# A change to a kernel

A Trainium2 kernel in Tile. Each change is traced through the code before it is run; then its result is given, and at the end why.

## The inputs

From the reference program:

~~~python
D_MODEL = 2048
BATCH = 1
SEQ = 512
DEPTH = 1
HEAD_DIM = 128
N_MIX_HEADS = D_MODEL // HEAD_DIM
A_HEADS = N_MIX_HEADS // 4
B_HEADS = (N_MIX_HEADS - A_HEADS) // 2
C_HEADS = N_MIX_HEADS - A_HEADS - B_HEADS
A_DK = HEAD_DIM
A_DV = HEAD_DIM
A_W = A_HEADS * A_DK
B_W = B_HEADS * HEAD_DIM
C_W = C_HEADS * HEAD_DIM
MIX_W = A_W + B_W + C_W
IN_SPLITS = [A_W, A_W, A_W, A_W, B_W, B_W, B_W, B_HEADS, C_W, C_W, C_W]
IN_COLS = sum(IN_SPLITS)
A_CHUNK = 64
B_Q_BLOCK = 128
C_BLOCK = 256
C_TOPK = 3
C_Q_BLOCK = 64
D_FF = 5632
CONV_W = 3
PLE_DIM = 256
EPS = 1e-6
TINY = 1e-30
NEG = -1e30
kernel_name = "hymba_style_hgrn2_fox_moba_hybrid"
_drawn_inputs = setup_inputs
def setup_inputs(seed: int = 0) -> dict:
    key = jax.random.key(seed)
    ks = jax.random.split(key, 21)
    f32 = jnp.float32
    def nrm(k, shape, scale):
        return jax.random.normal(k, shape, f32) * scale
    return {
        "x": nrm(ks[0], (BATCH, SEQ, D_MODEL), 1.0),
        "p": nrm(ks[1], (DEPTH, BATCH, SEQ, PLE_DIM), 1.0),
        "attn_norm": 1.0 + nrm(ks[2], (DEPTH, D_MODEL), 0.02),
        "w_in": nrm(ks[3], (DEPTH, D_MODEL, IN_COLS), D_MODEL ** -0.5),
        "fox_bf": nrm(ks[4], (DEPTH, B_HEADS), 0.1),
        "lb_logits": nrm(ks[5], (DEPTH, A_W), 0.1),
        "hgrn_onorm": 1.0 + nrm(ks[6], (DEPTH, A_DV), 0.02),
        "fox_qnorm": 1.0 + nrm(ks[7], (DEPTH, HEAD_DIM), 0.02),
        "fox_knorm": 1.0 + nrm(ks[8], (DEPTH, HEAD_DIM), 0.02),
        "moba_qnorm": 1.0 + nrm(ks[9], (DEPTH, HEAD_DIM), 0.02),
        "moba_knorm": 1.0 + nrm(ks[10], (DEPTH, HEAD_DIM), 0.02),
        "w_out": nrm(ks[11], (DEPTH, MIX_W, D_MODEL), MIX_W ** -0.5),
        "ffn_norm": 1.0 + nrm(ks[12], (DEPTH, D_MODEL), 0.02),
        "w_gate": nrm(ks[13], (DEPTH, D_MODEL, D_FF), D_MODEL ** -0.5),
        "w_up": nrm(ks[14], (DEPTH, D_MODEL, D_FF), D_MODEL ** -0.5),
        "conv_w": nrm(ks[15], (DEPTH, CONV_W, D_FF), CONV_W ** -0.5),
        "conv_b": nrm(ks[16], (DEPTH, D_FF), 0.01),
        "w_down": nrm(ks[17], (DEPTH, D_FF, D_MODEL), D_FF ** -0.5),
        "ple_norm": 1.0 + nrm(ks[18], (DEPTH, D_MODEL), 0.02),
        "w_ple_gate": nrm(ks[19], (DEPTH, D_MODEL, D_MODEL), D_MODEL ** -0.5),
        "w_ple_proj": nrm(ks[20], (DEPTH, PLE_DIM, D_MODEL), PLE_DIM ** -0.5),
    }
def setup_inputs(seed=0):
    import zlib
    import numpy as np
    out = dict(_drawn_inputs(seed))
    spreads = {}
    factors = {'attn_norm': 4.015,
     'fox_bf': 4.382,
     'hgrn_onorm': 8.0,
     'fox_qnorm': 8.0,
     'fox_knorm': 8.0,
     'moba_qnorm': 8.0,
     'moba_knorm': 8.0,
     'ffn_norm': 11.855,
     'conv_b': 32.2,
     'ple_norm': 200.0,
     'p': 8.0,
     'w_ple_gate': 8.0,
     'w_ple_proj': 8.0}
    for name, (base, spread) in spreads.items():
        noise = np.random.default_rng([zlib.crc32(name.encode()), seed]).standard_normal(out[name].shape)
        drawn = base * np.exp(spread * noise) if base else spread * noise
        out[name] = __import__('jax').numpy.asarray(drawn.astype(out[name].dtype))
    for name, factor in factors.items():
        out[name] = (out[name] * factor).astype(out[name].dtype)
    return out
~~~

## The kernel

This version passes the check below. Parts that the changes do not touch are left out, as marked.

~~~python
import math
from contextlib import ExitStack
import concourse.bass as bass
import concourse.tile as tile
from concourse import mybir
from concourse._compat import with_exitstack
from concourse.masks import make_identity
F32 = mybir.dt.float32
F32R = mybir.dt.float32r
I32 = mybir.dt.int32
AF = mybir.ActivationFunctionType
ALU = mybir.AluOpType
AX = mybir.AxisListType
P = 128
T = 512
NT = T // P
D = 2048
KT = D // P
NB = 512
A_H, B_H, C_H = 4, 6, 6
D_FF = 5632
NJ = D_FF // NB
PLE = 256
EPS = 1e-6
TINY = 1e-30
NEG = -1e30
QSCALE = 128 ** -0.5
AQ, AFC, AI, AG = 0, 512, 1024, 1536
BQ, BK, BV, BF_ = 2048, 2816, 3584, 4352
# ... lines 30 to 42 stand in the diff
    ctx: ExitStack,
    tc: tile.TileContext,
    x, p, attn_norm, w_in, fox_bf, lb_logits, hgrn_onorm, fox_qnorm, fox_knorm,
    moba_qnorm, moba_knorm, w_out, ffn_norm, w_gate, w_up, conv_w, conv_b, w_down,
    ple_norm, w_ple_gate, w_ple_proj, out,
):
    nc = tc.nc
    PE, ACT, DVE, POOL, SP = nc.tensor, nc.scalar, nc.vector, nc.gpsimd, nc.sync
    x, p, out = x[0], p[0, 0], out[0]
# ... lines 52 to 65 stand in the diff
        return f"{s}_{uid[0]}"
    def page(s="pg", dt=F32):
        return pages.tile([P, NB], dt, tag="pg", name=name(s))
    def small(s="sm"):
        return spool.tile([P, 16], F32, tag="sm", name=name(s))
    def const(shape, s, dt=F32):
        return cpool.tile(shape, dt, tag=s, name=s)
    def mbank():
        return mpsum.tile([P, NB], F32, tag="m", name=name("m"))
    ident = const([P, P], "ident")
    make_identity(nc, ident)
    ones = const([P, P], "ones")
    POOL.memset(ones, 1.0)
    neghalf = const([P, 16], "neghalf")
    POOL.memset(neghalf, -0.5)
    warm = const([P, 1], "warm")
    def rsqrt(y, a, n):
        t = small("nt")
        POOL.tensor_tensor(y[:, :n], a[:, :n], neghalf[:, :n], op=ALU.pow)
        POOL.tensor_tensor(t[:, :n], y[:, :n], y[:, :n], op=ALU.mult)
        POOL.tensor_tensor(t[:, :n], t[:, :n], a[:, :n], op=ALU.mult)
        POOL.tensor_scalar(t[:, :n], t[:, :n], -0.5, 1.5, op0=ALU.mult, op1=ALU.add)
        POOL.tensor_tensor(y[:, :n], y[:, :n], t[:, :n], op=ALU.mult)
    groups = []
    bg = []
    later = []
    def tick():
        for g in list(bg):
            try:
                next(g)
            except StopIteration:
                bg.remove(g)
    def after(gen):
        def g():
            yield
            yield from gen
        bg.append(g())
    def drain(*gens):
        for g in gens:
            while g in bg:
                try:
                    next(g)
# ... lines 108 to 197 stand in the diff
            tick()
    def rows_to_columns(parts, t):
        n = sum(r for _, r in parts)
        raw = page("rows")
        POOL.memset(raw[:, :P], 0.0)
        o = 0
        for ap, r in parts:
            SP.dma_start(raw[o : o + r, :P], ap)
            o += r
        for _ in range(10):
            yield
        ps = mbank()
        PE.transpose(ps[:, :P], raw[:, :P], ident)
        yield
        DVE.tensor_copy(t, ps[:, :n])
        yield
    def rows(ap, r):
        return ap.rearrange("o (r c) -> (o r) c", c=P) if r > 1 else ap
    xp = [[None] * 4 for _ in range(4)]
    xk = [None] * 4
    def load_xk(kt):
        xk[kt] = page("x").rearrange("p (t c) -> p t c", t=4)
        SP.dma_start(xk[kt], x[:, kt * P : kt * P + P].rearrange("(t p) c -> p t c", p=P))
    def load_x(c):
        for t in range(NT):
            xp[t][c] = page("x")
            SP.dma_start(xp[t][c], x[t * P : t * P + P, c * NB : c * NB + NB])
    g_attn = const([P, KT], "g_attn")
    gains = const([P, 41], "gains")
    def load_g_attn():
        load_xk(0)
        raw = page("ga")
# ... lines 230 to 232 left out
        ps = mbank()
# ... lines 234 to 247 left out
    g_ffn, g_ple, lbl = gains[:, 0:KT], gains[:, KT : 2 * KT], gains[:, 32:36]
    g_on, g_fq, g_fk, g_mq, g_mk = (gains[:, 36 + i : 37 + i] for i in range(5))
    state = {}
    class Act:
        def __init__(self, gain):
            self.gain = gain
            self.h, self.l = [None] * KT, [None] * KT
            self.ss = const([P, 4, 7], name("ss"))
            POOL.memset(self.ss, 0.0)
            self.rstd = const([P, 4], name("rstd"))
            self.rb = None
            self.done = 0
            self.stats = 0
        def get(self, kt):
            return self.h[kt], self.l[kt]
        def turn(self, kt, src):
            c, o = kt // 4, (kt % 4) * P
            ps = mbank()
            for t in range(NT):
                s = src[t][c][:, o : o + P] if c or src is not xp else xk[kt][:, t, :]
                PE.transpose(ps[:, t * P : t * P + P], s, ident)
            self.h[kt], self.l[kt] = page("ah", F32R), page("al", F32R)
            gk = self.gain[:, kt : kt + 1]
            ACT.activation(self.h[kt], ps, AF.Copy, scale=gk)
            DVE.scalar_tensor_tensor(
                self.l[kt], ps, gk, self.h[kt].bitcast(F32), op0=ALU.mult, op1=ALU.subtract
            )
            self.done += 1
        def stat(self, t, c, src):
            junk = page("junk")
            ACT.activation(junk, src[t][c], AF.Square, accum_out=self.ss[:, t, 3 + c : 4 + c])
        def finish(self):
            a = small("a")
            DVE.tensor_reduce(a[:, :4], self.ss, axis=AX.X, op=ALU.add)
            POOL.tensor_scalar(a[:, :4], a[:, :4], 1.0 / D, EPS, op0=ALU.mult, op1=ALU.add)
            rsqrt(self.rstd, a, 4)
            self.stats = 1
        def broadcast(self):
            dg = page("dg")
            for t in range(NT):
                DVE.tensor_scalar(dg[:, t * P : t * P + P], ident, self.rstd[:, t : t + 1], None, op0=ALU.mult)
            yield
            yield
# ... lines 291 to 297 stand in the diff
            for t in range(NT):
                self.stat(t, c, src)
                yield
        def turn_gen(self, src, c):
            yield
            for k in range(4):
                self.turn(4 * c + k, src)
                yield
        def finish_gen(self, rb):
            self.finish()
            yield
            if rb:
                yield from self.broadcast()
                yield
    aT, cT, eT = Act(g_attn), Act(g_ffn), Act(g_ple)
    def need_turned(act):
        def need(kts):
            while act.done <= kts[-1]:
                assert bg
                tick()
        return need
    lb, oml = const([P, A_H], "lb"), const([P, A_H], "oml")
    def lower_bounds():
# ... lines 321 to 323 left out
        DVE.tensor_tensor(e[:, :n], lbl, m[:, :n], op=ALU.subtract)
# ... lines 325 to 333 left out
    def level_masks():
        for h in (1, 2, 4, 8, 16, 32, 64):
            nb = 64 // h
# ... lines 337 to 347 left out
            key = len(lvl) % 2
            if key == 0:
                state["mi"] = pages.tile([P, NB], I32, tag="pg", name=name("mi"))
# ... lines 351 to 359 left out
        DVE.tensor_tensor(a_q[b], ps, aT.rb, op=ALU.mult)
# ... lines 361 to 363 left out
        DVE.tensor_tensor(z, ps, aT.rb, op=ALU.mult)
        ACT.activation(f, z, AF.Sigmoid)
        ACT.activation(k, z, AF.Sigmoid, scale=-1.0)
        DVE.tensor_scalar(f, f, oml[:, b : b + 1], lb[:, b : b + 1], op0=ALU.mult, op1=ALU.add)
        DVE.tensor_scalar(f, f, TINY, None, op0=ALU.max)
# ... lines 369 to 376 left out
    def hgrn(heads):
        for h in heads:
# ... lines 379 to 450 left out
            sq, st, rs = page("asq"), small("ast"), small("ars")
# ... lines 452 to 472 left out
    units = [
        dict(heads=[("C", 0), ("C", 1), ("B", 4), ("B", 5)]),
        dict(heads=[("B", 0), ("B", 1), ("B", 2), ("B", 3)]),
        dict(heads=[("C", 2), ("C", 3), ("C", 4), ("C", 5)]),
# ... lines 477 to 479 left out
        for kind, i in heads:
# ... lines 481 to 497 left out
        ACT.activation(a, a, AF.Exp, scale=-1.0)
        ACT.activation(a, a, AF.Ln, bias=1.0)
        DVE.tensor_scalar(m, z, 0.0, None, op0=ALU.min)
# ... lines 501 to 513 left out
        ps = mbank()
# ... lines 515 to 522 left out
        ps = mbank()
# ... lines 524 to 531 left out
        POOL.iota(di, pattern=[[1, NB]], base=-(NB - P), channel_multiplier=-1)
# ... lines 533 to 538 left out
    def evac_qk(u, key):
        def evac(b, ps):
            t = page("nat")
            ACT.copy(t, ps)
            u.setdefault(key, [None] * 4)[b] = t
            if b == 3:
                g = prep(u, key)
                u["prep" + key] = g
                bg.append(g)
        return evac
    def evac_v(u, lo, n, gates=False, last=True):
        def evac(b, ps):
            v = u.setdefault("v", [None] * 4)
            if v[b] is None:
                v[b] = (page("vh", F32R), page("vl", F32R))
            r = aT.rstd[:, b : b + 1]
            vh, vl = (t[:, lo : lo + n] for t in v[b])
            ACT.activation(vh, ps[:, :n], AF.Copy, scale=r)
            DVE.scalar_tensor_tensor(vl, ps[:, :n], r, vh.bitcast(F32), op0=ALU.mult, op1=ALU.subtract)
            if gates:
                DVE.scalar_tensor_tensor(
                    fox["z"][:, b, :], ps[:, n : n + B_H], aT.rstd[:, b : b + 1], fox["bf"],
                    op0=ALU.mult, op1=ALU.add,
                )
            if b == 3:
                if gates:
                    bg.append(fox_gates())
                if last:
                    u["vdone"] = True
        return evac
    def prep(u, key):
        nat = u[key]
        heads = u["heads"]
        st, c = small("qst"), small("qc")
# ... lines 573 to 579 left out
        rb = aT.rstd.unsqueeze(2).to_broadcast([P, 4, 4])
# ... lines 581 to 585 left out
        POOL.tensor_tensor(cv, cv, rb, op=ALU.mult)
# ... lines 587 to 596 left out
        for h in range(4):
# ... lines 598 to 602 left out
            kind = heads[h][0]
# ... lines 604 to 620 left out
    def attention(u):
        heads = u["heads"]
        tiles = [(h, i) for h in range(4) for i in range(NT)]
        S, Pt, Tp, pts, hv, pvs = {}, {}, {}, {}, {}, {}
        sums, parts = {}, {}
        def setup(h):
            kind, idx = heads[h]
# ... lines 628 to 637 left out
        def split(h):
            parts[h] = []
            for t in (u["qT"][h], u["kT"][h]):
                th, tl = page("th", F32R), page("tl", F32R)
                ACT.copy(th, t)
                DVE.tensor_tensor(tl, t, th.bitcast(F32), op=ALU.subtract)
                parts[h] += [th, tl]
        def gate(h):
            kind, idx = heads[h]
# ... lines 647 to 655 left out
        def bias(n):
            h, i = tiles[n]
            kind, idx = heads[h]
# ... lines 659 to 666 left out
            else:
                sl = 2.0 ** (-8.0 * (idx + 1) / C_H)
# ... lines 669 to 710 left out
        def turned(n):
# ... lines 712 to 715 left out
            src = Tp.pop(n)[:, : (i + 1) * P].rearrange("p (j t) -> p j t", t=P)
            ACT.copy(ph, src)
            DVE.tensor_tensor(pl, src, ph.bitcast(F32), op=ALU.subtract)
        def pv(h):
# ... lines 720 to 723 left out
            for j in range(NT):
                o = pvs[h][:, j * P :]
                vh, vl = (t[:, h * P : h * P + P] for t in u["v"][j])
# ... lines 727 to 729 left out
        def finish(h):
            kind, idx = heads[h]
            kt = (A_H if kind == "B" else A_H + B_H) + idx
# ... lines 733 to 743 left out
        for n in range(len(tiles) + 3):
# ... lines 745 to 760 left out
            if n < len(tiles):
# ... lines 762 to 764 left out
                if i == 3 and h < 3:
                    split(h + 1)
            if n >= 5 and (n - 5) % 4 == 0:
                yield from pv((n - 5) // 4)
            yield
    def split_mix(kts):
        for kt in kts:
            mixh[kt], mixl[kt] = page("mh", F32R), page("ml", F32R)
            ACT.copy(mixh[kt], mix[kt])
            DVE.tensor_tensor(mixl[kt], mix[kt], mixh[kt].bitcast(F32), op=ALU.subtract)
            mix[kt] = None
            yield
    hp = [[None] * 4 for _ in range(4)]
    def load_h(c):
        for t in range(NT):
            hp[t][c] = page("h")
            SP.dma_start(hp[t][c], x[t * P : t * P + P, c * NB : c * NB + NB])
            yield
    def evac_o1(c):
        def evac(b, ps):
            DVE.tensor_tensor(hp[b][c], ps, hp[b][c], op=ALU.add)
        return evac
    def evac_o2(c):
# ... lines 788 to 796 stand in the diff
            yield from act.finish_gen(rb)
    conv = {}
    gg = {}
    hid = {}
    def conv_constants():
        r = lambda ap: ap.rearrange("o (r c) -> (o r) c", c=P)
        n = D_FF // P
        conv["w01"], conv["w2b"] = const([P, 2 * n], "cw01"), const([P, 2 * n], "cw2b")
        yield from rows_to_columns([(r(conv_w[0][0:1]), n), (r(conv_w[0][1:2]), n)], conv["w01"])
        yield
        yield from rows_to_columns([(r(conv_w[0][2:3]), n), (r(conv_b), n)], conv["w2b"])
        yield
    def conv_col(k, ct):
        n = D_FF // P
# ... lines 811 to 855 stand in the diff
        pt = [page("p") for _ in range(2)]
        for t in range(NT):
            SP.dma_start(pt[t // 2][:, (t % 2) * PLE : (t % 2) * PLE + PLE], p[t * P : t * P + P, :])
        yield
        yield
        for k in range(2):
            ps = mbank()
            for t in range(NT):
                o = (t % 2) * PLE + k * P
                PE.transpose(ps[:, t * P : t * P + P], pt[t // 2][:, o : o + P], ident)
            ph[k], pl[k] = page("ph", F32R), page("pl", F32R)
# ... lines 867 to 877 stand in the diff
            m = NB // 2 if (b, c) == (3, 3) else NB
            for o in range(0, NB, m):
                s, sg = slice(o, o + m), page("sg")
                ACT.activation(sg[:, s], ps[:, s], AF.Sigmoid, scale=eT.rstd[:, b : b + 1])
                DVE.tensor_tensor(sg[:, s], sg[:, s], q[:, s], op=ALU.mult)
                DVE.tensor_tensor(sg[:, s], sg[:, s], hp[b][c][:, s], op=ALU.add)
                SP.dma_start(out[b * P : b * P + P, c * NB + o : c * NB + o + m], sg[:, s])
        return evac
    allk = list(range(KT))
    krow = lambda kt: kt * P
    need_a = need_turned(aT)
    def once(fn):
        done = []
        def need(kts):
            if not done:
                done.append(1)
                fn()
        return need
    first = [[0], [1], [2], [3], [4, 5], [6, 7], [8, 9, 10, 11], [12, 13, 14, 15]]
    groups.append(Group(2, w_in, krow, [(AI, NB)], aT.get, allk, evac_ai, need=need_a, kgs=first))
    groups.append(Group(1, w_in, krow, [(AQ, NB)], aT.get, allk, evac_aq))
    groups.append(Group(1, w_in, krow, [(AFC, NB)], aT.get, allk, evac_af))
    def evac_ag_last(b, ps):
        evac_ag(b, ps)
        if b == 3:
            state["ag"] = 1
    groups.append(Group(2, w_in, krow, [(AG, NB)], aT.get, allk, evac_ag_last))
    for n, u in enumerate(units):
        heads = u["heads"]
        need = None
        if n == 0:
            need = once(lambda: bg.extend([fox_constants(), moba_constants()]))
        if n == 2:
            vneed = once(lambda: (drain(*state["A"]), bg.append(split_mix([0, 1, 2, 3]))))
        groups.append(Group(2, w_in, krow, columns(heads, BQ, CQ), aT.get, allk, evac_qk(u, "q"), need=need))
        groups.append(Group(2, w_in, krow, columns(heads, BK, CK), aT.get, allk, evac_qk(u, "k")))
        if n == 0:
            groups.append(
                Group(2, w_in, krow, [(BV + 4 * P, 2 * P + B_H)], aT.get, allk, evac_v(u, 256, 256, True, False), kpg=8, kpc=4)
            )
            groups.append(Group(2, w_in, krow, [(CV, 2 * P)], aT.get, allk, evac_v(u, 0, 256), kpg=8, kpc=4))
        else:
            groups.append(
                Group(2, w_in, krow, columns(heads, BV, CV), aT.get, allk, evac_v(u, 0, NB), need=vneed if n == 2 else None)
            )
    units[1]["split"] = units[2]["split"] = True
    mk = lambda kt: (mixh[kt], mixl[kt])
    order1 = [0, 1, 2, 3, 8, 9, 10, 11, 4, 5, 6, 7]
    for c in range(4):
        def need(kts, c=c):
            if c == 0 and kts[0] == 0:
                drain(units[0]["attn"])
                bg.append(split_mix([8, 9, 10, 11]))
                bg.append(load_h(0))
            if c == 0 and kts[0] == 4:
                drain(units[1]["attn"])
            while c == 0 and mixh[kts[-1]] is None:
                tick()
            if c < 3 and kts[0] == 8:
# ... lines 937 to 967 stand in the diff
        load_xk(1)
        advance_dma(2)
        load_xk(2)
        advance_dma(3)
        load_xk(3)
        advance_split(1)
        aT.turn(0, xp)
        def stat_k(kt):
            sq = page("sq")
            ACT.activation(sq, xk[kt].rearrange("p t c -> p (t c)"), AF.Square)
            DVE.tensor_reduce(aT.ss[:, :, kt], sq.rearrange("p (t c) -> p t c", t=4), axis=AX.X, op=ALU.add)
        plan = {}
        def at(n, fn, *args):
            plan.setdefault(n, []).append((fn, args))
        for i in (1, 2, 3):
            at(4 * i - 3, aT.turn, i, xp)
            at(4 * i - 3, load_x, i)
        for i in range(4):
            at(12 + 2 * i, aT.turn, 4 + i, xp)
            at(13 + 2 * i, stat_k, i)
        for i in range(8):
            at(20 + i, aT.turn, 8 + i, xp)
        for i, n in enumerate((20, 21, 22, 23, 24, 24, 25, 25, 26, 26, 27, 27)):
            at(n, aT.stat, i % 4, 1 + i // 4, xp)
# ... lines 992 to 1005 left out
def kernel(**inputs):
# ... lines 1007 to 1013 left out
    for name in _INS:
        a = _np.ascontiguousarray(inputs[name])
        arrays[f"in_{name}_dram"] = a
        args.append(nc.dram_tensor(f"in_{name}_dram", a.shape, _mybir.dt.from_np(a.dtype), kind="ExternalInput").ap())
    for i, (shape, dtype) in enumerate(_OUTS):
        dt = _mybir.dt.from_np(_np.dtype(dtype))
        args.append(nc.dram_tensor(f"out_{i}_dram", shape, dt, kind="ExternalOutput").ap())
# ... lines 1021 to 1025 left out
~~~

## The check

Each version is built for the chip and then run in the instruction-level simulator with its race detector on. The run must end, and the outputs must be finite and agree with the reference within bounds. A version can fail by a data race, a semaphore race, a deadlock, NaN or inf, wrong values, a read of memory that it has not written, or a refusal by the build. The simulator fills memory that was never written with NaN and refuses most reads of bytes that still belong to an earlier tile. Tile gives a tile its slot at its first write; tiles of one tag take their slots in the order in which the code first writes them, while other ready work may be reordered; a deadlock over slots is found when the kernel is built.

## Change 1, to the kernel above

~~~diff
--- before.py
+++ after.py
@@ -30,13 +30,14 @@
 CQ, CK, CV = 4358, 5126, 5894
 CHUNK = 1056
 class Group:
-    def __init__(self, form, w, rows, cols, act, kts, evac, need=None, kpg=4, kpc=2, kgs=None):
+    def __init__(self, form, w, rows, cols, act, kts, evac, need=None, kpg=4, kpc=2, kgs=None, banks="gggg"):
         self.form, self.w, self.rows, self.cols, self.act = form, w, rows, cols, act
         self.n = sum(n for _, n in cols)
         self.evac = evac
         self.need = need
         self.kgs = kgs or [kts[i : i + kpg] for i in range(0, len(kts), kpg)]
         self.kpc = kpc
+        self.banks = banks
         self.ps = None
 @with_exitstack
 def hybrid_layer_kernel(
@@ -52,14 +53,21 @@
     w_in, w_out, w_gate, w_up = w_in[0], w_out[0], w_gate[0], w_up[0]
     w_down, w_ple_gate, w_ple_proj = w_down[0], w_ple_gate[0], w_ple_proj[0]
     wpool = ctx.enter_context(tc.tile_pool(name="wpool", bufs=4))
-    pages = ctx.enter_context(tc.tile_pool(name="pages", bufs=67))
+    pages = ctx.enter_context(tc.tile_pool(name="pages", bufs=69))
     cpool = ctx.enter_context(tc.tile_pool(name="cpool", bufs=1))
     spool = ctx.enter_context(tc.tile_pool(name="spool", bufs=40))
-    bpool = ctx.enter_context(tc.tile_pool(name="bpool", bufs=1))
     dpool = ctx.enter_context(tc.tile_pool(name="dpool", bufs=1, space=bass.MemoryType.DRAM))
     gpsum = ctx.enter_context(tc.tile_pool(name="gpsum", bufs=4, space=bass.MemoryType.PSUM))
     mpsum = ctx.enter_context(tc.tile_pool(name="mpsum", bufs=4, space=bass.MemoryType.PSUM))
+    bctx = ExitStack()
+    bpool = bctx.enter_context(tc.tile_pool(name="bpool", bufs=1))
     ctx.enter_context(tc.manual_schedule())
+    xp_ = {}
+    def open_xpool():
+        bctx.close()
+        xp_["p"] = ctx.enter_context(tc.tile_pool(name="xpool", bufs=2, reuse_waits="tile"))
+    def xtile(tag):
+        return xp_["p"].tile([P, 1024], F32, tag=tag, name=name(tag))
     uid = [0]
     def name(s):
         uid[0] += 1
@@ -108,90 +116,228 @@
                 except StopIteration:
                     bg.remove(g)
     chunks = []
-    wstate = {"dma": 0, "split": 0}
-    class Chunk:
-        pass
-    def chunk_dma(c):
-        g = c.g
-        c.raw = wpool.tile([P, CHUNK], F32, tag="raw", name=name("raw"), bufs=3)
-        v = c.raw[:, : c.nk * g.n].rearrange("p (k n) -> p k n", k=c.nk)
-        o = 0
-        r0 = g.rows(c.kts[0])
-        for c0, n in g.cols:
-            SP.dma_start(
-                v[:, :, o : o + n],
-                g.w[r0 : r0 + c.nk * P, c0 : c0 + n].rearrange("(k p) n -> p k n", p=P),
-            )
-            o += n
-    def chunk_split(c):
-        m = c.nk * c.g.n
+    wstate = {"dma": 0, "split": 0, "pre": 0, "raws": 0}
+    def raw_tile():
+        wstate["raws"] += 1
+        return wpool.tile([P, CHUNK], F32, tag="raw", name=name("raw"), bufs=3)
+    def split_into(c, src, m):
         c.h = wpool.tile([P, CHUNK], F32R, tag="wh", name=name("wh"), bufs=4)
         c.l = wpool.tile([P, CHUNK], F32R, tag="wl", name=name("wl"), bufs=4)
-        ACT.copy(c.h[:, :m], c.raw[:, :m])
-        DVE.tensor_tensor(c.l[:, :m], c.raw[:, :m], c.h[:, :m].bitcast(F32), op=ALU.subtract)
-        c.raw = None
-    def advance_dma(upto):
+        ACT.copy(c.h[:, :m], src)
+        DVE.tensor_tensor(c.l[:, :m], src, c.h[:, :m].bitcast(F32), op=ALU.subtract)
+    class Chunk:
+        raw_need = 1
+        look = 3
+        def __init__(self, g, kts):
+            self.g, self.kts, self.nk = g, kts, len(kts)
+        def dma(self):
+            g = self.g
+            self.raw = raw_tile()
+            v = self.raw[:, : self.nk * g.n].rearrange("p (k n) -> p k n", k=self.nk)
+            o = 0
+            r0 = g.rows(self.kts[0])
+            for c0, n in g.cols:
+                SP.dma_start(
+                    v[:, :, o : o + n],
+                    g.w[r0 : r0 + self.nk * P, c0 : c0 + n].rearrange("(k p) n -> p k n", p=P),
+                )
+                o += n
+        def pre(self):
+            pass
+        def split(self):
+            m = self.nk * self.g.n
+            split_into(self, self.raw[:, :m], m)
+            self.raw = None
+            wstate["raws"] -= 1
+    class Pair:
+        def __init__(self, w, ct, dst):
+            self.w, self.ct, self.dst = w, ct, dst
+        def block(self, t, r, c):
+            n0 = (self.ct + c) * P
+            v = self.w.rearrange("(m r p) n -> r p m n", r=2, p=P)[r]
+            SP.dma_start(t[:, :1024].rearrange("p (m n) -> p m n", m=8), v[:, :, n0 : n0 + P])
+    OPERAND = dict(P1="A11", P2="A12", P3="S4", P4="A22", P5="S1", P6="S2", P7="S3")
+    class Product:
+        look = 4
+        def __init__(self, pair, kind):
+            self.pair, self.kind = pair, kind
+            self.raw_need = 1 if kind in ("P1", "P5", "P2") else 0
+        def dma(self):
+            p_ = self.pair
+            if self.kind == "P1":
+                p_.b11 = raw_tile()
+                p_.block(p_.b11, 0, 0)
+            elif self.kind == "P5":
+                p_.b12 = raw_tile()
+                p_.block(p_.b12, 0, 1)
+            elif self.kind == "P6":
+                p_.b22 = xtile("b22")
+                p_.block(p_.b22, 1, 1)
+            elif self.kind == "P2":
+                p_.b21 = raw_tile()
+                p_.block(p_.b21, 1, 0)
+        def pre(self):
+            p_, n = self.pair, 1024
+            if self.kind == "P5":
+                p_.t1 = xtile("T")
+                DVE.tensor_tensor(p_.t1, p_.b12[:, :n], p_.b11[:, :n], op=ALU.subtract)
+                wstate["raws"] -= 1
+            elif self.kind == "P6":
+                p_.t2 = xtile("T")
+                DVE.tensor_tensor(p_.t2, p_.b22, p_.t1, op=ALU.subtract)
+            elif self.kind == "P7":
+                p_.t3 = xtile("T")
+                DVE.tensor_tensor(p_.t3, p_.b22, p_.b12[:, :n], op=ALU.subtract)
+                wstate["raws"] -= 1
+            elif self.kind == "P4":
+                DVE.tensor_tensor(p_.t2, p_.b21[:, :n], p_.t2, op=ALU.subtract)
+                wstate["raws"] -= 1
+        def split(self):
+            p_ = self.pair
+            src = dict(
+                P1=lambda: p_.b11, P2=lambda: p_.b21, P3=lambda: p_.b22, P4=lambda: p_.t2, P5=lambda: p_.t1,
+                P6=lambda: p_.t2, P7=lambda: p_.t3,
+            )[self.kind]()
+            split_into(self, src[:, :1024], 1024)
+    def advance_dma(upto, must=False):
         while wstate["dma"] < min(upto, len(chunks)):
-            chunk_dma(chunks[wstate["dma"]])
+            c = chunks[wstate["dma"]]
+            if wstate["raws"] + c.raw_need > 3:
+                assert not must
+                return
+            c.dma()
             wstate["dma"] += 1
     def advance_split(upto):
         while wstate["split"] < min(upto, len(chunks)):
-            advance_dma(wstate["split"] + 1)
-            chunk_split(chunks[wstate["split"]])
+            n = wstate["split"]
+            advance_dma(n + 1, True)
+            ahead = n + 2 if n + 1 < len(chunks) and isinstance(chunks[n + 1], Product) else n + 1
+            advance_dma(ahead, True)
+            while wstate["pre"] < min(ahead, len(chunks)):
+                chunks[wstate["pre"]].pre()
+                wstate["pre"] += 1
+            chunks[n].split()
             wstate["split"] += 1
-            advance_dma(wstate["split"] + 3)
+            advance_dma(n + 1 + chunks[n].look)
+    def run_group(g, i, kts, cs, nxt):
+        last = i == len(g.kgs) - 1
+        if g.need:
+            g.need(kts)
+        advance_split(cs[-1].i + 1)
+        nb = len(g.banks)
+        if i == 0:
+            g.ps = [None] * nb
+        for b in range(nb):
+            if b < len(nxt):
+                advance_split(nxt[b].i + 1)
+            if i == 0:
+                g.ps[b] = gpsum.tile([P, NB], F32, tag="g", name=name("g")) if g.banks[b] == "g" else mbank()
+            ps = g.ps[b]
+            n = min(g.n, NB)
+            cc, t = b // 4, b % 4
+            for c in cs:
+                vh = c.h[:, : c.nk * g.n].rearrange("p (k n) -> p k n", k=c.nk)
+                vl = c.l[:, : c.nk * g.n].rearrange("p (k n) -> p k n", k=c.nk)
+                for k, kt in enumerate(c.kts):
+                    ah, al = g.act(kt)
+                    st = i == 0 and kt == kts[0]
+                    sp = last and kt == kts[-1]
+                    if g.form == 1:
+                        wh, wl = vh[:, k, b * P : b * P + P], vl[:, k, b * P : b * P + P]
+                        PE.matmul(ps, wh, ah, start=st, stop=False)
+                        PE.matmul(ps, wh, al, start=False, stop=False)
+                        PE.matmul(ps, wl, ah, start=False, stop=sp)
+                    else:
+                        o = ps[:, :n]
+                        th, tl = ah[:, t * P : t * P + P], al[:, t * P : t * P + P]
+                        ch, cl = vh[:, k, cc * NB : cc * NB + n], vl[:, k, cc * NB : cc * NB + n]
+                        PE.matmul(o, th, ch, start=st, stop=False)
+                        PE.matmul(o, th, cl, start=False, stop=False)
+                        PE.matmul(o, tl, ch, start=False, stop=sp)
+            while later:
+                later.pop(0)()
+            if last:
+                later.append(lambda g=g, b=b, ps=ps: g.evac(b, ps))
+            tick()
+        if last:
+            g.ps = None
+    def run_product(c):
+        p_, kind = c.pair, c.kind
+        if c.need:
+            c.need()
+        advance_split(c.i + 3)
+        m = T // 2
+        if kind == "P1":
+            p_.x = gpsum.tile([P, NB], F32, tag="g", name=name("x"))
+        elif kind == "P2":
+            p_.y = mbank()
+        elif kind == "P5":
+            p_.z = mbank()
+        ps = dict(P1="x", P6="x", P7="x", P4="x", P2="y", P5="z", P3="z")[kind]
+        ps = getattr(p_, ps)[:, :m]
+        st, sp = kind in ("P1", "P2", "P5"), kind in ("P1", "P6", "P7", "P4", "P2", "P5", "P3")
+        vh = c.h[:, :1024].rearrange("p (k n) -> p k n", k=8)
+        vl = c.l[:, :1024].rearrange("p (k n) -> p k n", k=8)
+        for k in range(8):
+            ah, al = sop[OPERAND[kind], k]
+            PE.matmul(ps, vh[:, k, :], ah, start=st and k == 0, stop=False)
+            PE.matmul(ps, vh[:, k, :], al, start=False, stop=False)
+            PE.matmul(ps, vl[:, k, :], ah, start=False, stop=sp and k == 7)
+            if k == 3:
+                tick()
+        while later:
+            later.pop(0)()
+        later.append(lambda: evac_product(p_, kind))
+        tick()
+    def evac_product(p_, kind):
+        m = T // 2
+        x = p_.x[:, :m]
+        if kind == "P1":
+            p_.s = [page("ps") for _ in range(2)]
+            p_.u = [page("pu") for _ in range(2)]
+            p_.s1, p_.s2, p_.s3 = p_.s[0][:, :m], p_.s[0][:, m:], p_.s[1][:, :m]
+            ACT.copy(p_.s1, x)
+        elif kind == "P6":
+            ACT.copy(p_.s2, x)
+        elif kind == "P2":
+            DVE.tensor_tensor(p_.u[0][:, :m], p_.y[:, :m], p_.s1, op=ALU.add)
+        elif kind == "P7":
+            ACT.copy(p_.s3, x)
+            DVE.tensor_tensor(p_.u[1][:, m:], p_.z[:, :m], p_.s3, op=ALU.add)
+        elif kind == "P4":
+            ACT.copy(p_.u[0][:, m:], x)
+        elif kind == "P3":
+            DVE.tensor_tensor(p_.u[1][:, :m], p_.z[:, :m], p_.s2, op=ALU.add)
+            bg.append(store_pair(p_))
+    def store_pair(p_):
+        for c in range(2):
+            yield
+            yield
+            SP.dma_start(p_.dst(p_.ct + c), p_.u[c])
+    sop = {}
     def run_groups(on_start=None):
         flat = []
         for g in groups:
+            if isinstance(g, Product):
+                g.i = len(chunks)
+                chunks.append(g)
+                flat.append((g, 0, None, [g]))
+                continue
             for i, kts in enumerate(g.kgs):
                 cs = []
                 for a in range(0, len(kts), g.kpc):
-                    c = Chunk()
-                    c.g, c.kts, c.nk = g, kts[a : a + g.kpc], len(kts[a : a + g.kpc])
+                    c = Chunk(g, kts[a : a + g.kpc])
                     c.i = len(chunks)
                     chunks.append(c)
                     cs.append(c)
                 flat.append((g, i, kts, cs))
         on_start()
         for n, (g, i, kts, cs) in enumerate(flat):
-            last = i == len(g.kgs) - 1
-            if g.need:
-                g.need(kts)
-            advance_split(cs[-1].i + 1)
             nxt = flat[n + 1][3] if n + 1 < len(flat) else []
-            if i == 0:
-                g.ps = [None] * 4
-            for b in range(4):
-                if b < len(nxt):
-                    advance_split(nxt[b].i + 1)
-                if i == 0:
-                    g.ps[b] = gpsum.tile([P, NB], F32, tag="g", name=name("g"))
-                ps = g.ps[b]
-                for c in cs:
-                    vh = c.h[:, : c.nk * g.n].rearrange("p (k n) -> p k n", k=c.nk)
-                    vl = c.l[:, : c.nk * g.n].rearrange("p (k n) -> p k n", k=c.nk)
-                    for k, kt in enumerate(c.kts):
-                        ah, al = g.act(kt)
-                        st = i == 0 and kt == kts[0]
-                        sp = last and kt == kts[-1]
-                        if g.form == 1:
-                            wh, wl = vh[:, k, b * P : b * P + P], vl[:, k, b * P : b * P + P]
-                            PE.matmul(ps, wh, ah, start=st, stop=False)
-                            PE.matmul(ps, wh, al, start=False, stop=False)
-                            PE.matmul(ps, wl, ah, start=False, stop=sp)
-                        else:
-                            o = ps[:, : g.n]
-                            th, tl = ah[:, b * P : b * P + P], al[:, b * P : b * P + P]
-                            PE.matmul(o, th, vh[:, k, :], start=st, stop=False)
-                            PE.matmul(o, th, vl[:, k, :], start=False, stop=False)
-                            PE.matmul(o, tl, vh[:, k, :], start=False, stop=sp)
-                while later:
-                    later.pop(0)()
-                if last:
-                    later.append(lambda g=g, b=b, ps=ps: g.evac(b, ps))
-                tick()
-            if last:
-                g.ps = None
+            if isinstance(g, Product):
+                run_product(g)
+            else:
+                run_group(g, i, kts, cs, nxt)
         while later:
             later.pop(0)()
         while bg:
@@ -291,7 +437,7 @@
             ps = mbank()
             for t in range(NT):
                 PE.matmul(ps[:, t * P : t * P + P], ones, dg[:, t * P : t * P + P], start=True, stop=True)
-            self.rb = page("rb")
+            self.rb = page("rb") if self is aT else const([P, NB], "rb")
             yield
             DVE.tensor_copy(self.rb, ps)
         def stat_gen(self, src, c):
@@ -788,9 +934,78 @@
         def evac(b, ps):
             DVE.tensor_tensor(hp[b][c], ps, hp[b][c], op=ALU.add)
             if b == 3:
-                bg.append(cT.turn_gen(hp, c))
-                bg.append(stats_then(cT, c, True))
+                state["h"] = c
+                if c == 0:
+                    bg.append(operands_all())
+                bg.append(stats_store(c))
         return evac
+    def operands_all():
+        for c in range(4):
+            while state["h"] < c:
+                yield
+            yield from operands(c)
+    def stats_store(c):
+        for t in range(NT):
+            cT.stat(t, c, hp)
+            yield
+        while state.get("operands", -1) < c:
+            yield
+        for t in range(NT):
+            hd[t, c] = dpool.tile([P, NB], F32, tag=name("hd"), name=name("hd"))
+            SP.dma_start(hd[t, c], hp[t][c])
+        if c == 3:
+            yield from cT.finish_gen(True)
+    hd = {}
+    def operands(c):
+        m = T // 2
+        at = [xtile("T").rearrange("p (i t) -> p i t", i=2) for _ in range(2)]
+        for k in range(4):
+            kt = 4 * c + k
+            ps = mbank()
+            for t in range(NT):
+                PE.transpose(ps[:, t * P : t * P + P], hp[t][c][:, k * P : k * P + P], ident)
+            ACT.activation(at[k % 2][:, k // 2, :], ps, AF.Copy, scale=g_ffn[:, kt : kt + 1])
+            if k % 2:
+                yield
+        a11, a21 = at[0][:, :, :m], at[0][:, :, m:]
+        a12, a22 = at[1][:, :, :m], at[1][:, :, m:]
+        def temp(a, b, op):
+            t = page("st").rearrange("p (i t) -> p i t", i=2)
+            DVE.tensor_tensor(t, a, b, op=op)
+            return t
+        def high(key, src):
+            h = page("sh", F32R).rearrange("p (i t) -> p i t", i=2)
+            ACT.copy(h, src)
+            return key, src, h
+        def low(key, src, h):
+            l = page("sl", F32R).rearrange("p (i t) -> p i t", i=2)
+            DVE.tensor_tensor(l, src, h.bitcast(F32), op=ALU.subtract)
+            for i in range(2):
+                sop[key, 2 * c + i] = h[:, i, :], l[:, i, :]
+        p1 = high("A11", a11)
+        s1 = temp(a21, a22, ALU.add)
+        p5 = high("S1", s1)
+        low(*p1)
+        s2 = temp(s1, a11, ALU.subtract)
+        p6 = high("S2", s2)
+        low(*p5)
+        p2 = high("A12", a12)
+        low(*p6)
+        yield
+        s3 = temp(a11, a21, ALU.subtract)
+        p7 = high("S3", s3)
+        low(*p2)
+        p4 = high("A22", a22)
+        low(*p7)
+        s4 = temp(a12, s2, ALU.subtract)
+        p3 = high("S4", s4)
+        low(*p4)
+        low(*p3)
+        state["operands"] = c
+        yield
+    def need_operands():
+        while state.get("operands") != 3:
+            tick()
     def stats_then(act, c, rb):
         yield from act.stat_gen(hp, c)
         if c == 3:
@@ -811,45 +1026,96 @@
         if k < 2:
             return conv["w01"][:, k * n + ct : k * n + ct + 1]
         return conv["w2b"][:, (k - 2) * n + ct : (k - 2) * n + ct + 1]
-    def evac_gate(j):
+    gd, ud = {}, {}
+    def pair_dst(d):
+        def dst(ct):
+            d[ct] = dpool.tile([P, T], F32, tag=name("gu"), name=name("gu"))
+            return d[ct]
+        return dst
+    NC = D_FF // P
+    cur = {"kt": -1}
+    gp = {}
+    def gated_load():
+        for kt in range(NC):
+            while kt > cur["post"] + 2 or kt not in gd or kt not in ud:
+                yield
+            g, u = page("g"), page("u")
+            SP.dma_start(g, gd[kt])
+            SP.dma_start(u, ud[kt])
+            gp[kt] = g, u
+            yield
+    def gated(kt):
+        g, u = gp.pop(kt)
+        z = page("z")
+        DVE.tensor_tensor(z, g, cT.rb, op=ALU.mult)
+        ACT.activation(g, z, AF.Identity, scale=conv_col(2, kt), bias=conv_col(3, kt))
+        yield
+        DVE.scalar_tensor_tensor(
+            g[:, 1:], z[:, : T - 1], conv_col(1, kt), g[:, 1:], op0=ALU.mult, op1=ALU.add
+        )
+        DVE.scalar_tensor_tensor(
+            g[:, 2:], z[:, : T - 2], conv_col(0, kt), g[:, 2:], op0=ALU.mult, op1=ALU.add
+        )
+        ACT.activation(g, g, AF.Gelu_apprx_tanh)
+        yield
+        DVE.tensor_tensor(u, g, u, op=ALU.mult)
+        hid_raw[kt] = u
+        yield from hid_split(kt)
+    hid_raw = {}
+    def hid_split(kt):
+        u = hid_raw[kt]
+        hh, hl = page("hh", F32R), page("hl", F32R)
+        ACT.copy(hh, u)
+        yield
+        DVE.tensor_tensor(hl, u, hh.bitcast(F32), op=ALU.subtract)
+        hid[kt] = hh, hl
+        yield
+    def gated_all():
+        for kt in range(NC):
+            while kt > cur["kt"] + 4 or kt not in gp:
+                yield
+            cur["post"] = kt
+            bg.append(gated(kt))
+            yield
+            yield
+            yield
+    def split_all():
+        for kt in range(NC):
+            while kt > cur["kt"] + 4:
+                yield
+            bg.append(hid_split(kt))
+            yield
+            yield
+            yield
+    def load_h2(cs):
+        for c in cs:
+            for t in range(NT):
+                hp[t][c] = page("h")
+                SP.dma_start(hp[t][c], hd[t, c])
+                yield
+    def need_hidden(kts):
+        while kts[-1] not in hid:
+            assert bg
+            tick()
+        cur["kt"] = kts[-1]
+    def evac_down(cs):
         def evac(b, ps):
-            ct = 4 * j + b
-            z, y = page("z"), page("y")
-            DVE.tensor_tensor(z, ps, cT.rb, op=ALU.mult)
-            ACT.activation(y, z, AF.Identity, scale=conv_col(2, ct), bias=conv_col(3, ct))
-            gg[j, b] = y
-            def rest():
-                DVE.scalar_tensor_tensor(
-                    y[:, 1:], z[:, : T - 1], conv_col(1, ct), y[:, 1:], op0=ALU.mult, op1=ALU.add
-                )
-                DVE.scalar_tensor_tensor(
-                    y[:, 2:], z[:, : T - 2], conv_col(0, ct), y[:, 2:], op0=ALU.mult, op1=ALU.add
-                )
-                yield
-                ACT.activation(y, y, AF.Gelu_apprx_tanh)
-                POOL.tensor_tensor(y, y, cT.rb, op=ALU.mult)
-                yield
-            after(rest())
+            c, t = cs[b // 4], b % 4
+            DVE.scalar_tensor_tensor(
+                hp[t][c], ps, cT.rstd[:, t : t + 1], hp[t][c], op0=ALU.mult, op1=ALU.add
+            )
+            if t == 3:
+                bg.append(stats_then(eT, c, False))
+                turns.append(c)
+                if c == 2:
+                    bg.append(turn_all())
         return evac
-    def evac_up(j):
-        def evac(b, ps):
-            y = gg.pop((j, b))
-            DVE.tensor_tensor(y, ps, y, op=ALU.mult)
-            hh, hl = page("hh", F32R), page("hl", F32R)
-            ACT.copy(hh, y)
-            hid[4 * j + b] = (hh, hl)
-            def rest():
-                DVE.tensor_tensor(hl, y, hh.bitcast(F32), op=ALU.subtract)
-                yield
-            after(rest())
-        return evac
-    def evac_down(j, c):
-        def evac(b, ps):
-            DVE.tensor_tensor(hp[b][c], ps, hp[b][c], op=ALU.add)
-            if b == 3 and j == NJ - 1:
-                bg.append(eT.turn_gen(hp, c))
-                bg.append(stats_then(eT, c, False))
-        return evac
+    turns = []
+    def turn_all():
+        for c in range(4):
+            while c not in turns:
+                yield
+            yield from eT.turn_gen(hp, c)
     ph, pl = [None] * 2, [None] * 2
     pp = {}
     def load_p():
@@ -867,11 +1133,27 @@
             ACT.copy(ph[k], ps)
             DVE.tensor_tensor(pl[k], ps, ph[k].bitcast(F32), op=ALU.subtract)
             yield
+    ppd = {}
     def evac_pp(c):
         def evac(b, ps):
+            if b % 2 == 0:
+                pp["t"] = xtile("b22")
+                ACT.copy(pp["t"][:, :NB], ps)
+            else:
+                t = pp["t"]
+                DVE.tensor_copy(t[:, NB:], ps)
+                ppd[c, b // 2] = dpool.tile([P, 2 * NB], F32, tag=name("ppd"), name=name("ppd"))
+                d = ppd[c, b // 2]
+                def store():
+                    yield
+                    SP.dma_start(d, t)
+                after(store())
+        return evac
+    def load_pp(c):
+        for b in range(NT):
             pp[b, c] = page("pp")
-            ACT.copy(pp[b, c], ps)
-        return evac
+            SP.dma_start(pp[b, c], ppd[c, b // 2][:, (b % 2) * NB : (b % 2) * NB + NB])
+            yield
     def evac_ple(c):
         def evac(b, ps):
             q = pp.pop((b, c))
@@ -937,31 +1219,56 @@
                 bg.append(load_h(c + 1))
         groups.append(Group(2, w_out, krow, [(c * NB, NB)], mk, order1, evac_o1(c), need=need))
     for c in range(4):
-        need = once(lambda: (drain(units[2]["attn"]), bg.append(conv_constants()))) if c == 0 else None
+        need = None
+        if c == 0:
+            need = once(lambda: (drain(units[2]["attn"]), open_xpool(), bg.append(conv_constants())))
+        elif c == 2:
+            need = once(lambda: bg.append(load_p()))
         groups.append(Group(2, w_out, krow, [(c * NB, NB)], mk, [12, 13, 14, 15], evac_o2(c), need=need))
-    def ffn1(j, w, evac):
-        groups.append(
-            Group(1, w, krow, [(j * NB, NB)], cT.get, allk, evac(j), need=need_turned(cT) if j == 0 else None)
-        )
-    def ffn2(j):
-        rows_ = lambda kt: kt * P
-        for c in range(4):
-            groups.append(
-                Group(2, w_down, rows_, [(c * NB, NB)], hid.__getitem__, [4 * j + k for k in range(4)], evac_down(j, c))
-            )
-    ffn1(0, w_gate, evac_gate)
-    ffn1(0, w_up, evac_up)
-    for j in range(1, NJ):
-        ffn1(j, w_gate, evac_gate)
-        ffn2(j - 1)
-        if j == NJ - 1:
-            groups[-1].need = once(lambda: bg.append(load_p()))
-        ffn1(j, w_up, evac_up)
     for c in range(4):
         groups.append(Group(2, w_ple_proj, krow, [(c * NB, NB)], lambda kt: (ph[kt], pl[kt]), [0, 1], evac_pp(c)))
-    ffn2(NJ - 1)
+    pairs = []
+    for q in range(NC // 2):
+        pairs.append(Pair(w_gate, 2 * q, pair_dst(gd)))
+        pairs.append(Pair(w_up, 2 * q, pair_dst(ud)))
+    order = [(0, "P1")]
+    for r in range(len(pairs)):
+        order += [(r, "P5"), (r, "P6"), (r, "P2"), (r, "P7"), (r + 1, "P1"), (r, "P4"), (r, "P3")]
+    for r, kind in order:
+        if r < len(pairs):
+            c = Product(pairs[r], kind)
+            c.need = None
+            groups.append(c)
+            if (r, kind) == (0, "P1"):
+                c.need = need_operands
+            if (r, kind) == (len(pairs) - 1, "P6"):
+                def begin_down():
+                    cur["post"] = -1
+                    bg.extend([gated_load(), gated_all()])
+                c.need = begin_down
+    for cs in ((0, 1), (2, 3)):
+        def need(kts, cs=cs):
+            if kts[0] == 0:
+                cur["kt"] = -1
+                if cs[0]:
+                    hid.clear()
+                    bg.append(split_all())
+            if kts[0] == NC - 6:
+                bg.append(load_h2(cs))
+            if cs[0] and kts[0] == NC - 2:
+                bg.append(load_pp(0))
+            need_hidden(kts)
+        groups.append(
+            Group(2, w_down, krow, [(cs[0] * NB, 2 * NB)], hid.__getitem__, list(range(NC)), evac_down(cs),
+                  need=need, kpg=2, kpc=1, banks="mmmmgggg")
+        )
+    need_e = need_turned(eT)
     for c in range(4):
-        groups.append(Group(2, w_ple_gate, krow, [(c * NB, NB)], eT.get, allk, evac_ple(c), need=need_turned(eT)))
+        def need(kts, c=c):
+            if c < 3 and kts[0] == 8:
+                bg.append(load_pp(c + 1))
+            need_e(kts)
+        groups.append(Group(2, w_ple_gate, krow, [(c * NB, NB)], eT.get, allk, evac_ple(c), need=need))
     def start():
         load_g_attn()
         advance_dma(1)
~~~

### Trace

1. The hunks in order, without judgement.
   - `Group` gains `banks`.
   - `pages` goes from 67 to 69. `bpool` gets its own `ExitStack` and is replaced by `xpool` (`bufs=2`, tags `T` and `b22`, 4096 bytes per partition per slot).
   - Chunk handling gains `raws`, `pre`, `Pair` and `Product`. `run_group` takes eight banks. `run_product` uses x in gpsum and y, z in mpsum.
   - `rb` becomes a const for acts other than `aT`.
   - `evac_o2` now starts `operands_all` and `stats_store`. `hp` goes to DRAM tiles `hd`.
   - Gate and up outputs go through DRAM (`gd`, `ud`). `gated`, `split_all` and `load_h2` are new, and `evac_down` is rewritten.
   - `evac_pp` packs two results into `xtile("b22")` and stores them to `ppd`. `load_pp` reads them back.
   - The group list is reordered: w_out, w_ple_proj, 44 pairs, two down groups, w_ple_gate.

2. Is the seven-product algebra right? `at[k % 2]` splits by k-tile parity and `:m`/`m:` by token half. `block(t, r, c)` picks parity r and column tile c, so operand and weight parities agree.
   - S1=A21+A22, S2=S1-A11, S3=A11-A21, S4=A12-S2. T1=B12-B11, T2=B22-T1, T3=B22-B12. P4 uses B21-T2.
   - x holds P1, then +P6, +P7, +P4, which ends as C21. y+s1 is C11. z (P5)+s3 is C22. z (P5+P3)+s2 is C12.
   - The stores match: `u[0][:, :m]`, `u[0][:, m:]`, `u[1][:, m:]`, `u[1][:, :m]`. This closes.

3. Does an evacuation see the right partial sum? Evacuations are deferred by one product. P1's is emitted after P5's matmuls and before P6's. P6's falls after P2's and before P7's. P7's falls after the next P1's and before P4's and P3's. Only P1, P2 and P5 carry start, each in its own bank, so the written bits stay set for P6, P7, P4 and P3. The Trainium skill's PSUM page allows a synchronised read in the middle of a group. Closed as to which sum each evacuation reads.

4. Raw slots. `P5.pre` lowers `raws` before `P1.split` reads b11 in the first pair, yet no DMA is issued between those calls. In steady state, with indices P1=0, P5=1, P6=2, P2=3, P7=4, P1'=5, P4=6, P3=7, P5'=8: b12 is released at n=3, b21 at n=5, b11' at n=7. The count peaks at 3 and no `must` call needs a fourth. Closed.

5. Tag `T`. T3 is first written at n=3, after P5's split at n=1 and `P6.pre`, the last readers of T1. T1' comes at n=7, after T3's split at n=4. T2 is rewritten in place by `P4.pre` at n=5, after P6's split at n=2. Two slots suffice.

6. Pages. Operands take 14 pages per c, 56 in all. During operands(3) the count is 42+15+4 (hp)+4 (ph, pl)=65, plus a junk page and the `rows` page of `conv_constants`. Products need 56+8. Near the end of the first down group, 44 raw u pages, 4+8 hid and 8 hp give 64. All stay below 69. The SBUF total cannot be formed because `bpool` and many consts are left out.

7. PSUM in the down groups. `mmmm` holds all four mpsum slots. `turn_all` is appended only when `c == 2` is evacuated at b=3, and by then the four m banks have their evacuations emitted. Closed. The missing `cT.rb` on the up side is made good by `cT.rstd[:, t : t + 1]` in `evac_down`, with tokens on partitions.

8. Tag `b22` has two users: `p_.b22 = xtile("b22")` in P6's DMA and `pp["t"] = xtile("b22")` in `evac_pp`. The question is whether the look-ahead brings P6 of pair 0 in while the projection tiles are held.
   - Each w_ple_proj group has one chunk. Call c=3's chunk n, so P1=n+1, P5=n+2, P6=n+3.
   - Splitting n-1 (group c=1, b=0) allows DMAs below n+3, which leaves `raws` at 3: n, P1, P5.
   - Splitting n happens in group c=2 at b=0. `raws` drops to 2, `advance_dma(n + 4)` runs, and P6's `raw_need` is 0. So `p_.block(p_.b22, 1, 1)` on SP is the first write of a b22 tile at the top of step c=2, b=0.

9. The pp tiles by steps. `evac(b)` runs one step late, before that step's tick. `after(store())` needs three ticks: the outer yield, the inner yield, then `SP.dma_start(d, t)`.
   - A(c=0): evac b=1 at c=0 step 2, store at the tick of c=1 step 0.
   - B(c=0): evac b=3 at c=1 step 0, store at the tick of c=1 step 2.
   - A(c=1): first write at c=1 step 1, slot free. Evac b=1 at step 2, ticks at steps 2 and 3, then its store at the tick of c=2 step 0.
   - B(c=1): first write at c=1 step 3, in the slot of B(c=0). Its second half is written at c=2 step 0 and stored at the tick of step 2.
   - So two slots just serve the projection alone.

10. At the top of c=2 step 0 both slots are taken: A(c=1) awaits its store, B(c=1) its second half and store. The P6 load needs a third slot. The earliest release is A(c=1)'s store, which is also an SP DMA and is emitted at the end of that step, behind the load. Could an extra tick bring the store forward? The proj groups have no `need`, and `advance_split` does not tick. It cannot.

11. With SP kept in code order, the b22 load waits for A(c=1)'s release, that release needs the store, and the store stands behind the load on SP. That is a cycle. The pool is used under `tc.manual_schedule()`, whose name suggests that code order is kept. If the scheduler may move the ready store ahead of the blocked load, the cycle opens. A(c=2) at step 1 then similarly waits for B(c=1)'s store of step 2, but across ACT and SP, which closes no cycle by itself.

12. Remaining places. The `hd` loads come at kts[0]==38, with at least 17 ticks before the first evacuation for 8 loads. `load_pp(0)` is appended at 42, `load_pp(c+1)` at kts[0]==8, so each is ready before its evacuation. `gd` and `ud` membership is tested before the loads. `conv_constants` starts after `open_xpool`. Nothing further fails.

13. Weighing. Arithmetic, accumulation and page counts hold. The one fault found is the third claimant on the two-slot tag `b22`, blocking the SP queue ahead of the store that would free it. It is fixed by the emission order and would be met at build. The remaining doubt is whether SP work may be reordered. The forecast is a deadlock over slots.

Verdict before the run: it deadlocks (chance of passing: 36 in 100).

### Result

The version deadlocked.

~~~text
DeadlockException: Deadlock detected!
Tile b22_1442_7644 (needed by I-7645, InstDMACopy from kernel.py::158) is waiting for a slot of tag 'b22' of pool 'xpool' (bufs=2); all of that tag's slots are held by b22_1431_7606, b22_1437_7630.
Tile g_1457_7694 (needed by I-7695, InstMatmult from kernel.py::254) is waiting for a slot of tag 'g' of pool 'gpsum' (bufs=4); all of that tag's slots are held by g_1443_7646, g_1446_7658, g_1448_7667, g_1451_7677.
If the tiles on a line above must be live at the same time, raise bufs= for their tag or give some of them another tag.
  line 1328, in kernel: with _tile.TileContext(nc) as tc:
~~~

## Why change 1 failed

Another version passed the same check. Against the failing version:

~~~diff
--- before.py
+++ after.py
@@ -275,14 +275,14 @@
             p_.z = mbank()
         ps = dict(P1="x", P6="x", P7="x", P4="x", P2="y", P5="z", P3="z")[kind]
         ps = getattr(p_, ps)[:, :m]
-        st, sp = kind in ("P1", "P2", "P5"), kind in ("P1", "P6", "P7", "P4", "P2", "P5", "P3")
+        st = kind in ("P1", "P2", "P5")
         vh = c.h[:, :1024].rearrange("p (k n) -> p k n", k=8)
         vl = c.l[:, :1024].rearrange("p (k n) -> p k n", k=8)
         for k in range(8):
             ah, al = sop[OPERAND[kind], k]
-            PE.matmul(ps, vh[:, k, :], ah, start=st and k == 0, stop=False)
-            PE.matmul(ps, vh[:, k, :], al, start=False, stop=False)
-            PE.matmul(ps, vl[:, k, :], ah, start=False, stop=sp and k == 7)
+            PE.matmul(ps, vh[:, k, :], ah, start=st and k == 0, stop=False, skip_group_check=not st)
+            PE.matmul(ps, vh[:, k, :], al, start=False, stop=False, skip_group_check=not st)
+            PE.matmul(ps, vl[:, k, :], ah, start=False, stop=k == 7, skip_group_check=not st)
             if k == 3:
                 tick()
         while later:
@@ -1136,23 +1136,18 @@
     ppd = {}
     def evac_pp(c):
         def evac(b, ps):
+            t = xtile("b22")[:, :NB] if c < 2 else page("ppe")
             if b % 2 == 0:
-                pp["t"] = xtile("b22")
-                ACT.copy(pp["t"][:, :NB], ps)
+                ACT.copy(t, ps)
             else:
-                t = pp["t"]
-                DVE.tensor_copy(t[:, NB:], ps)
-                ppd[c, b // 2] = dpool.tile([P, 2 * NB], F32, tag=name("ppd"), name=name("ppd"))
-                d = ppd[c, b // 2]
-                def store():
-                    yield
-                    SP.dma_start(d, t)
-                after(store())
+                DVE.tensor_copy(t, ps)
+            ppd[b, c] = dpool.tile([P, NB], F32, tag=name("ppd"), name=name("ppd"))
+            SP.dma_start(ppd[b, c], t)
         return evac
     def load_pp(c):
         for b in range(NT):
             pp[b, c] = page("pp")
-            SP.dma_start(pp[b, c], ppd[c, b // 2][:, (b % 2) * NB : (b % 2) * NB + NB])
+            SP.dma_start(pp[b, c], ppd[b, c])
             yield
     def evac_ple(c):
         def evac(b, ps):
@@ -1233,7 +1228,12 @@
         pairs.append(Pair(w_up, 2 * q, pair_dst(ud)))
     order = [(0, "P1")]
     for r in range(len(pairs)):
-        order += [(r, "P5"), (r, "P6"), (r, "P2"), (r, "P7"), (r + 1, "P1"), (r, "P4"), (r, "P3")]
+        if r < len(pairs) - 1:
+            order += [(r, "P5"), (r, "P6"), (r, "P2"), (r, "P7"), (r + 1, "P1"), (r, "P4"), (r, "P3")]
+        else:
+            order.insert(-1, (r, "P5"))
+            order.insert(-1, (r, "P6"))
+            order += [(r, "P7"), (r, "P2"), (r, "P4"), (r, "P3")]
     for r, kind in order:
         if r < len(pairs):
             c = Product(pairs[r], kind)
~~~

The scratch tag `b22` of `xpool` has `bufs=2` but three claimants. `evac_pp` takes `xtile("b22")` at each even b and holds it until the odd half is copied and the deferred `store()` runs three ticks later. `Product.dma` for P6 also takes one, with `raw_need` 0, so the raw limit does not hold it back.

When projection group c=2 begins, `advance_split` on the c=3 chunk calls `advance_dma(n + 1 + chunks[n].look)`, which reaches P6. Its load I-7645 needs `b22_1442`. By the name order the holders, `b22_1431` and `b22_1437`, are the two tiles of c=1. The store of the first comes at the end of that step, on the same SP queue behind the load. The load waits for that store's release, and the store waits behind the load.

The `g` line likely follows from this. `g_1443` is evacuated into the next b22 tile in code order, after `b22_1442`, so `g_1457` finds no free bank.

The rule comes from the stated slot behaviour, first writes of a tag keep code order, together with `tc.manual_schedule()`, which keeps SP's instructions in code order; the message shows which tiles hold the slots.

Hunk 2 cures it. Each evacuation has its own tile and issues `SP.dma_start(ppd[b, c], t)` at once, and c=2 and c=3 use `page("ppe")`. The tiles written before P6's load are then stored ahead of it, so no b22 release that the load needs stands behind it.

On a chip. The build stops while the instructions are being ordered, so no program exists and nothing reaches a chip.

The trace in hindsight. Steps 8 to 11 decided it: P6's load is the third claimant, emitted before the store of the first c=1 tile. The tick counts recount correctly.

Step 3 is false for the last pair. It says P7's evacuation falls "after the next P1's and before P4's and P3's". There `(r + 1, "P1")` is dropped by `if r < len(pairs)`, so P4's matmuls follow P7's directly and `ACT.copy(p_.s3, x)` is emitted after them. `s3` would then include P4, a second fault the trace missed (not run). So "Nothing further fails" in step 12 and "Arithmetic, accumulation and page counts hold" in step 13 are false as well. Step 3 is also wrong that P1's evacuation falls after P5's matmuls: that holds for the first pair only. For later pairs it falls after the previous pair's P4 matmuls, which is harmless because those write another x tile.

Step 11 left SP reordering open as a guess, and the result settles that no reordering rescued this case. Step 6 left the SBUF total unformed because lines are left out.

To carry over. When a look-ahead DMA shares a small pool tag with tiles freed by deferred stores on the same queue, list the tag's first writes and each release in emission order, and check that no load waits on a store emitted behind it. When a rotated schedule drops an item at its last trip, recheck what that item kept apart.
